# A change to a kernel

A Trainium2 kernel in raw Bass for eight cores. Each change is traced through the code before it is run; then its result is given, and at the end why.

## The inputs

From the reference program:

~~~python
D_MODEL = 1024
BATCH = 4
SEQ = 4096
DEPTH = 1
HEAD_DIM = 64
HEADS_PER_GROUP = 8
DILATION_GROUPS = ((128, 1), (512, 4), (2048, 16))
N_GROUPS = len(DILATION_GROUPS)
ATTN_QKV_WIDTH = N_GROUPS * HEADS_PER_GROUP * HEAD_DIM
ATTN_OUT_WIDTH = HEADS_PER_GROUP * HEAD_DIM
BAND_BLOCK = 128
ROPE_THETA = 10000.0
LRU_WIDTH = 1024
LRU_BLOCKS = 16
LRU_BLOCK_WIDTH = LRU_WIDTH // LRU_BLOCKS
CONV_WIDTH = 4
LRU_C = 8.0
N_BRANCHES = 2
SPLIT_SIZES = (ATTN_QKV_WIDTH, ATTN_QKV_WIDTH, ATTN_QKV_WIDTH, ATTN_OUT_WIDTH,
               LRU_WIDTH, LRU_WIDTH, N_BRANCHES * D_MODEL)
IN_WIDTH = sum(SPLIT_SIZES)
SPLIT_POINTS = [int(v) for v in np.cumsum(SPLIT_SIZES)[:-1]]
DEEPNORM_ALPHA = (2.0 * DEPTH) ** 0.25
DEEPNORM_BETA = (8.0 * DEPTH) ** -0.25
LN_EPS = 1e-5
NEG_INF = -1e30
def setup_inputs(seed: int = 0) -> dict:
    key = jax.random.key(seed)
    ks = jax.random.split(key, 16)
    L, D = DEPTH, D_MODEL
    x = jax.random.normal(ks[0], (BATCH, SEQ, D), jnp.float32)
    w_in = jax.random.normal(ks[1], (L, D, IN_WIDTH), jnp.float32) * D ** -0.5
    v_lo, v_hi = 2 * ATTN_QKV_WIDTH, 3 * ATTN_QKV_WIDTH
    col_scale = jnp.ones((IN_WIDTH,), jnp.float32).at[v_lo:v_hi].set(DEEPNORM_BETA)
    w_in = w_in * col_scale
    b_in = 0.02 * jax.random.normal(ks[2], (L, IN_WIDTH), jnp.float32)
    conv_w = jax.random.normal(ks[3], (L, CONV_WIDTH, LRU_WIDTH), jnp.float32) * CONV_WIDTH ** -0.5
    conv_b = 0.02 * jax.random.normal(ks[4], (L, LRU_WIDTH), jnp.float32)
    lru_wr = jax.random.normal(ks[5], (L, LRU_BLOCKS, LRU_BLOCK_WIDTH, LRU_BLOCK_WIDTH), jnp.float32) * LRU_BLOCK_WIDTH ** -0.5
    lru_br = 0.02 * jax.random.normal(ks[6], (L, LRU_WIDTH), jnp.float32)
    lru_wi = jax.random.normal(ks[7], (L, LRU_BLOCKS, LRU_BLOCK_WIDTH, LRU_BLOCK_WIDTH), jnp.float32) * LRU_BLOCK_WIDTH ** -0.5
    lru_bi = 0.02 * jax.random.normal(ks[8], (L, LRU_WIDTH), jnp.float32)
    a_c = jax.random.uniform(ks[9], (L, LRU_WIDTH), jnp.float32, 0.9, 0.999)
    a0 = a_c ** (1.0 / LRU_C)
    lru_lambda = jnp.log(a0) - jnp.log1p(-a0)
    w_attn_proj = jax.random.normal(ks[10], (L, ATTN_OUT_WIDTH, D), jnp.float32) * ATTN_OUT_WIDTH ** -0.5 * DEEPNORM_BETA
    w_lru_proj = jax.random.normal(ks[11], (L, LRU_WIDTH, D), jnp.float32) * LRU_WIDTH ** -0.5 * DEEPNORM_BETA
    w_out = jax.random.normal(ks[12], (L, D, D), jnp.float32) * D ** -0.5 * DEEPNORM_BETA
    b_out = 0.02 * jax.random.normal(ks[13], (L, D), jnp.float32)
    ln_gain = 1.0 + 0.02 * jax.random.normal(ks[14], (L, D), jnp.float32)
    ln_bias = 0.02 * jax.random.normal(ks[15], (L, D), jnp.float32)
    return {"x": x, "w_in": w_in, "b_in": b_in, "conv_w": conv_w, "conv_b": conv_b,
            "lru_wr": lru_wr, "lru_br": lru_br, "lru_wi": lru_wi, "lru_bi": lru_bi,
            "lru_lambda": lru_lambda, "w_attn_proj": w_attn_proj, "w_lru_proj": w_lru_proj,
            "w_out": w_out, "b_out": b_out, "ln_gain": ln_gain, "ln_bias": ln_bias}
~~~

## The kernel

This version passes the check below. Parts that the changes do not touch are left out, as marked.

~~~python
import contextlib
import numpy as np
import concourse.bass as bass
import concourse.mybir as mybir
from concourse.bass_utils import run_bass_kernel_spmd
F32 = mybir.dt.float32
BF16 = mybir.dt.bfloat16
AF = mybir.ActivationFunctionType
ALU = mybir.AluOpType
NT = 2048
ALPHA = 2.0 ** 0.25
LN_EPS = 1e-5
DILS = (1, 4, 16)
C_BIN, C_CW, C_CB, C_BR, C_BI, C_LAM, C_FLAG, C_ONE, C_MHALF, NCST = 0, 72, 104, 112, 120, 128, 136, 137, 138, 140
D_HBIN, D_HBR, D_HBI, D_HSC, D_SC1, D_FBU, D_TMP, NCST2 = 0, 72, 80, 88, 96, 104, 112, 128
B_ID, B_PM, B_ONES, B_M, B_MH = 0, 128, 256, 320, 576
def gview(ap, d, j):
    if d == 1:
        return ap[:, 512 * j:512 * j + 512]
    if d == 4:
        return ap.rearrange("p (m r) -> p r m", r=4)[:, j, :]
    return ap.rearrange("p (m r) -> p r m", r=16)[:, 4 * j:4 * j + 4, :]
def dstview(buf, d, j):
    if d == 1:
        return buf[:, 512 * j:512 * j + 512]
    if d == 4:
        return buf.rearrange("p (r m) -> p r m", r=4)[:, :, 128 * j:128 * j + 128]
    return buf.rearrange("p (r m) -> p r m", r=16)[:, :, 32 * j:32 * j + 32]
def srcview(flat, d):
    if d == 1:
        return flat
    return flat.rearrange("p (m r) -> p r m", r=d)
def like(flat, ref):
    sh = ref.shape
    if len(sh) == 2:
        return flat
    return flat.rearrange("p (a b) -> p a b", a=sh[1])
GROUP_HALO = {1: 128, 4: 512, 16: 2048}
def kind_tiles(kind, d):
    out = [("m", 512 * j, 512) for j in range(4)]
    if kind in ("k", "v"):
        if d == 16:
            out += [("h", 512 * j, 512) for j in range(4)]
        else:
            out.append(("h", 2048 - GROUP_HALO[d], GROUP_HALO[d]))
    return out
def key_tiles(d):
    return [(s, kt) for s in range(d) for kt in range(-1, 16 // d)]
WORDER = []
# ... lines 50 to 59 left out
def build():
    nc = bass.Bass("TRN2", target_bir_lowering=False)
    dt = lambda name, shape, kind="ExternalInput": nc.dram_tensor(name, shape, F32, kind=kind).ap()
    xT_d = dt("xT", [8, 128, 4096])
    xres_d = dt("xres", [16, 128, 1024])
    win_d = dt("win", [72, 128, 1024])
    cst_d = dt("cst", [128, NCST])
    cb_d = dt("cb", [128, 1024])
    tab_d = dt("tab", [4, 128, 2048])
    bd_d = dt("bd", [2, 128, 1024])
# ... lines 70 to 74 left out
    with contextlib.ExitStack() as st:
        sem = lambda name: st.enter_context(nc.semaphore(name))
        sb = lambda name, shape, dtp: st.enter_context(nc.sbuf_tensor("s_" + name, shape, dtp))
        ps = lambda name, shape, dtp: st.enter_context(nc.psum_tensor(name, shape, dtp))
        XT = sb("XT", [128, 8 * 4096], BF16)
        XTv = XT[:].rearrange("p (k t) -> p k t", k=8)
        AG = sb("AG", [128, 4 * NT], BF16)
        AGv = AG[:].rearrange("p (k t) -> p k t", k=4)
        cst = sb("cst", [128, NCST], F32)
        cst2 = sb("cst2", [128, NCST2], F32)
        CB = sb("CB", [128, 704], BF16)
        wst = [sb("wst%d" % i, [128, 1024], F32) for i in range(2)]
        ARENA_F = 29952
        arena = sb("arena", [128, ARENA_F], F32)
        wbf = [arena[:, ARENA_F - 1536 + 512 * i:ARENA_F - 1024 + 512 * i].bitcast(BF16) for i in range(3)]
        pA = [ps("pA%d" % i, [128, 512], F32) for i in range(2)]
        pB = ps("pB", [128, 512], F32)
        pS = [ps("pS%d" % i, [128, 512], F32) for i in range(2)]
# ... lines 93 to 96 left out
        SBANK = [pS[0], pS[1], pA[0], pA[1]]
        XYSET = [(pX, pY), (pB, pT32)]
        P4 = [pA[0], pA[1], pX, pY]
        class Carver:
            def __init__(self, off=0):
                self.off = off
            def f32(self, n):
                a = arena[:, self.off:self.off + n]
                self.off += n
                assert self.off <= ARENA_F, self.off
                return a
            def bf16(self, n):
                return self.f32(n // 2).bitcast(BF16)
        col = lambda c: cst[:, c:c + 1]
        col2 = lambda c: cst2[:, c:c + 1]
        ident = CB[:, B_ID:B_ID + 128]
        permm = CB[:, B_PM:B_PM + 128]
        ones64 = CB[:, B_ONES:B_ONES + 64]
        maskM = CB[:, B_M:B_M + 256]
        maskH = CB[:, B_MH:B_MH + 128]
        xmain = lambda kc: XTv[:, kc, 2048:4096]
        xhalo = lambda kc: XTv[:, kc, 0:2048]
        cv = Carver()
        tabs = [cv.f32(2048) for _ in range(4)]
        accX = cv.f32(2048)
        accY = cv.f32(2048)
        QTP = [cv.bf16(2048) for _ in range(2)]
        KT = cv.bf16(4096)
        KTm = KT[:, 2048:4096]
        VK = cv.bf16(4096)
# ... lines 127 to 129 left out
        NPS = 6
        PT = [[cv.bf16(256) for _ in range(NPS)] for _ in range(2)]
        sgz = cv.f32(512)
        sgt = cv.f32(512)
        SG = cv.bf16(2048)
        fin = KT.bitcast(F32)
        VTN = cv.bf16(4096)
        cv = Carver()
        HG = cv.bf16(8 * NT)
        HGv = HG.rearrange("p (k t) -> p k t", k=8)
        UO = 8
# ... lines 141 to 152 left out
        BDR = cv.bf16(1024)
        BDI = cv.bf16(1024)
        DG = cv.bf16(4 * 128)
        hinit = cv.f32(2)
        WG = lambda i: XTv[:, i // 2, 1024 * (i % 2):1024 * (i % 2) + 1024]
        WAP = As[0].bitcast(BF16)
        WLP = [Ms[0].bitcast(BF16), ICs[0].bitcast(BF16)]
        WO = [As[1].bitcast(BF16), Ms[1].bitcast(BF16)]
        cv.off = us_mark
        MG1 = cv.bf16(8 * 512)
        MGv = [ICs[1].bitcast(BF16).rearrange("p (k t) -> p k t", k=8), MG1.rearrange("p (k t) -> p k t", k=8)]
        cv.off = ct_mark
        row = [cv.f32(1024) for _ in range(4)]
        bcb = [cv.f32(1024) for _ in range(3)]
        th = [[wst[i][:, 0:512], wst[i][:, 512:1024]] for i in range(2)]
        lnb = sb("lnb", [128, 2 * 24], F32)
        stats = [lnb[:, 24 * i:24 * i + 12] for i in range(2)]
        mv = [lnb[:, 24 * i + 12:24 * i + 24] for i in range(2)]
        YA, YB, OUT = [pX, pS[0]], [pY, pS[1]], [(pB[:, 0:512], pT32)]
        TAIL = [(pB[:, 0:512], pT32), (pA[0][:, 0:512], pA[1][:, 0:512]), (pX[:, 0:512], pY[:, 0:512]), (pS[0][:, 0:512], pS[1][:, 0:512])]
        d_wg = [sem("d_wg%d" % i) for i in range(8)]
        d_wap = sem("d_wap")
        d_wlp = sem("d_wlp")
        d_wo = sem("d_wo")
        AGf = AG[:].bitcast(F32)
        STAGE = [AGf[:, 1024 * i:1024 * i + 1024] for i in range(4)] + [wst[0][:], wst[1][:]]
        d_stage = [sem("d_stage%d" % i) for i in range(len(STAGE))]
        s_cast = {e: sem("s_cast_" + e) for e in ("act", "dve", "pool")}
        LOADS, of_slot, of_cast = [], [[] for _ in STAGE], {"act": 0, "dve": 0, "pool": 0}
        def plan_load(name, dram, dst, slot, eng):
            of_cast[eng] += 1
            LOADS.append((name, dram, dst, slot, eng, of_cast[eng], of_slot[slot][-1] if of_slot[slot] else None,
                          16 * (len(of_slot[slot]) + 1)))
            of_slot[slot].append(len(LOADS) - 1)
        plan_load("cb", cb_d[:, 0:704], CB[:], 4, "act")
        wc = xn = 0
        for j in (2, 3, 0, 1):
            if j == 0:
                for k in range(3):
                    plan_load(("w", k), win_d[WORDER[k]], wbf[k % 3], 4 + wc % 2, "act")
                    wc += 1
            for kc in range(8):
                plan_load(("x", j, kc), xT_d[kc, :, 1024 * j:1024 * j + 1024], XTv[:, kc, 1024 * j:1024 * j + 1024],
                          wc % 6, ("act", "dve", "pool")[xn % 3])
                wc += 1
                xn += 1
        for k in range(3, 56):
            if k == 42:
                plan_load(("bd", 0), bd_d[0], BDR, 4 + wc % 2, "act")
                plan_load(("bd", 1), bd_d[1], BDI, 4 + (wc + 1) % 2, "act")
                wc += 2
            plan_load(("w", k), win_d[WORDER[k]], wbf[k % 3], 4 + wc % 2, "act")
            wc += 1
        AT = {L[0]: i for i, L in enumerate(LOADS)}
        d_cst = sem("d_cst")
        d_tab = sem("d_tab")
        s_const = sem("s_const")
        s_lam = sem("s_lam")
        s_pj = sem("s_pj")
        s_ev = sem("s_ev")
# ... lines 213 to 226 left out
        s_lp = sem("s_lp")
# ... lines 228 to 242 left out
        s_zp = sem("s_zp")
# ... lines 244 to 247 left out
        s_gA = sem("s_gA")
        s_gB = sem("s_gB")
# ... lines 250 to 268 left out
        NCONST = 5
        N_PJ, N_ROPE = 208, 168
        UNITS = [(ch, hf) for ch in range(8) for hf in range(2)]
        NU = len(UNITS)
        NSTEP = 4 * NU + 12
        WDONE = []
# ... lines 275 to 281 left out
        ATT_END = [(s_pj, N_PJ), (s_ev, N_PJ), (s_rope, N_ROPE), (s_S, 552), (s_ex, 552), (s_pv, 192), (s_acc, 96), (s_fin, 12),
                   (s_sg, 16), (s_t1, 120), (s_pm, 120), (s_tr, 72), (s_vk, 72)]
        LRU_END = [(s_lp, 64), (s_u, 64), (s_cv, 64), (s_c, 64), (s_gt, 128), (s_M, 64), (s_sq, 16), (s_ic, 64), (s_h, 64),
                   (s_zp, 32), (s_zt, 32), (s_hg, 32)]
        MRG_END = [(s_thA, 32), (s_thB, 32), (s_m1, 32), (s_m2, 32)]
        USE4, AT4 = [], {}
        seen = {"z": 0, "c": 0, "u": 0}
        for step in range(NSTEP):
# ... lines 290 to 301 left out
        FREE4 = {"z": s_zt, "c": s_c, "u": s_u}
        def sp_program(sp):
            sp.dma_start(out=cst[:], in_=cst_d[:, :]).then_inc(d_cst, 16)
            for name, dram, _, slot, _, _, prev, _ in LOADS:
                if name == ("w", 3):
                    for i in range(4):
                        sp.dma_start(out=tabs[i], in_=tab_d[i]).then_inc(d_tab, 16)
                if name == ("bd", 0):
                    for s_, v_ in ATT_END:
                        sp.wait_ge(s_, v_)
                if prev is not None:
                    sp.wait_ge(s_cast[LOADS[prev][4]], LOADS[prev][5])
                dst = STAGE[slot][:, 0:704] if name == "cb" else STAGE[slot]
                sp.dma_start(out=dst, in_=dram).then_inc(d_stage[slot], 16)
            for s_, v_ in LRU_END:
                sp.wait_ge(s_, v_)
            for tt in range(4):
                sp.dma_start(out=row[tt], in_=xres_d[tt]).then_inc(d_row[tt], 16)
            for i in range(3):
                sp.dma_start(out=bcb[i], in_=bc_d[i]).then_inc(d_bc[i], 16)
            for tt in range(16):
                sp.wait_ge(s_yo, tt + 1)
                sp.dma_start(out=y_d[tt], in_=row[tt % 4]).then_inc(d_y[tt % 4], 16)
                if tt + 4 < 16:
                    sp.wait_ge(d_y[tt % 4], 16 * (tt // 4 + 1))
                    sp.dma_start(out=row[tt % 4], in_=xres_d[tt + 4]).then_inc(d_row[tt % 4], 16)
            for i in range(4):
                sp.wait_ge(d_y[i], 16 * 4)
        def pe_program(pe):
            xt_ready = set()
            def wait_x(lo, hi):
                for j in range(lo // 1024, (hi - 1) // 1024 + 1):
                    if j in xt_ready:
                        continue
                    xt_ready.add(j)
                    top = {}
                    for kc in range(8):
                        L = LOADS[AT[("x", j, kc)]]
                        top[L[4]] = L[5]
                    for e, v in top.items():
                        pe.wait_ge(s_cast[e], v)
            def wait_w(k):
                pe.wait_ge(s_cast["act"], LOADS[AT[("w", k)]][5])
            def mm8(dst, w, mov):
                for kc in range(8):
                    ins = pe.matmul(dst, lhsT=w[:, 128 * kc:128 * kc + 128], rhs=mov(kc), start=(kc == 0), stop=(kc == 7))
                return ins
            n = k = rope = unit = quarter = tr = e0 = pv0 = vk = 0
            pend = None
            def permute(i, cols, at):
                pe.wait_ge(s_ev, at + 1)
                if i:
                    pe.wait_ge(s_t2, i)
                if quarter:
                    pe.wait_ge(s_acc, 2 * quarter)
                pe.matmul(pB[:, 0:cols], lhsT=permm, rhs=kn[i % 2][:, 0:cols], start=True, stop=True).then_inc(s_pm, 1)
            for pair in range(4):
                for kind, g in [("s", 0)] + [(q, g) for g in range(3) for q in "kqv"]:
                    d = DILS[g]
                    nb = 16 // d
                    wait_w(k)
                    for half, c0, cols in kind_tiles(kind, d):
                        mov = xmain if half == "m" else xhalo
                        off = 2048 if half == "m" else 0
                        wait_x(off + c0, off + c0 + cols)
                        if n >= 2:
                            pe.wait_ge(s_ev, n - 1)
                        mm8(pA[n % 2][:, 0:cols], wbf[k % 3], lambda kc: mov(kc)[:, c0:c0 + cols]).then_inc(s_pj, 1)
                        if pend is not None:
                            permute(*pend)
                            pend = None
# ... lines 373 to 379 left out
                    VM, VH = VTN[:, 2048:4096], VTN[:, 0:2048]
# ... lines 381 to 451 left out
            def bank4(use):
                q = AT4[use]
                if q >= 4:
                    kind, i = USE4[q - 4]
                    pe.wait_ge(FREE4[kind], i + 1)
                return P4[q % 4]
            for step in range(NSTEP):
                for _ in range(2):
                    pe.matmul(pS[1][:, 0:512], lhsT=ident, rhs=XTv[:, 0, 2048:2560], start=True, stop=True)
                t = step - 3
                if 0 <= t < 4 * NU:
                    ch = UNITS[t // 4][0]
                    if t == 0:
                        pe.wait_ge(s_cast["act"], LOADS[AT[("bd", 1)]][5])
                    pe.wait_ge(s_c, t + 1)
                    if t:
                        pe.wait_ge(s_th, t)
                    pe.matmul(pB[:, 0:512], lhsT=BDR[:, 128 * ch:128 * ch + 128], rhs=Ct[t % 3][:], start=True, stop=True).then_inc(s_gt, 1)
                    if t:
                        pe.wait_ge(s_ti, t)
                    pe.matmul(pS[0][:, 0:512], lhsT=BDI[:, 128 * ch:128 * ch + 128], rhs=Ct[t % 3][:], start=True, stop=True).then_inc(s_gt, 1)
                for v in range(NU):
                    j = step - (4 * v + 7)
                    if 0 <= j < 4 and UNITS[v][1] == 1:
                        ch = UNITS[v][0]
                        kz = 55 if ch == 7 else 42 + 2 * ch
                        if j == 0:
                            wait_w(kz)
                        bank = bank4(("z", zi))
                        mm8(bank[:, 0:512], wbf[kz % 3], lambda kc: xmain(kc)[:, 512 * j:512 * j + 512]).then_inc(s_zp, 1)
                        zi += 1
                t = step - 1
                if 0 <= t < 4 * NU:
# ... lines 485 to 495 left out
                if t < 4 * NU:
# ... lines 497 to 499 left out
                    if j == 0 and hf == 0:
                        wait_w(ku)
                    bank = bank4(("u", t))
                    lo = 2048 * hf + 512 * j
                    mm8(bank[:, 0:512], wbf[ku % 3], lambda kc: XTv[:, kc, lo:lo + 512]).then_inc(s_lp, 1)
            def output(tt, banks, freed):
                for hf in range(2):
                    pe.wait_ge(s_mg, 8 * (tt // 4) + 8)
                    if tt == 0:
                        pe.wait_ge(d_wo, 16 * 8)
                    if freed:
                        pe.wait_ge(s_ysum, freed)
                    for kc in range(8):
                        ins = pe.matmul(banks[hf], lhsT=MGv[(tt // 4) % 2][:, kc, 128 * (tt % 4):128 * (tt % 4) + 128],
                                        rhs=WO[kc // 4][:, 1024 * (kc % 4) + 512 * hf:1024 * (kc % 4) + 512 * hf + 512],
                                        start=(kc == 0), stop=(kc == 7))
                    ins.then_inc(s_o, 1)
# ... lines 517 to 522 left out
            for j in range(4):
                sl = slice(512 * j, 512 * j + 512)
                for dc in range(8):
                    if j == 0:
                        pe.wait_ge(d_wg[dc], 32)
                    if t:
                        pe.wait_ge(s_thA, t)
                    mm8(pA[0][:, 0:512], WG(2 * dc), lambda kc: xmain(kc)[:, sl]).then_inc(s_gA, 1)
                    if t:
                        pe.wait_ge(s_thB, t)
                    mm8(pA[1][:, 0:512], WG(2 * dc + 1), lambda kc: xmain(kc)[:, sl]).then_inc(s_gB, 1)
                    if t >= 2:
                        pe.wait_ge(s_m1, t - 1)
                    if t == 0:
# ... lines 537 to 555 left out
            for s_, v_ in MRG_END:
                pe.wait_ge(s_, v_)
            for i in range(4):
                output(12 + i, TAIL[i], 24 if i == 0 else 0)
        def act_program(act):
            def cast(name):
                _, _, dst, slot, _, _, _, landed = LOADS[AT[name]]
                act.wait_ge(d_stage[slot], landed)
                src = STAGE[slot][:, 0:704] if name == "cb" else STAGE[slot]
                act.activation(out=dst, in_=src, func=AF.Identity).then_inc(s_cast["act"], 1)
            def cast_w(k):
                s_, v_ = WDONE[k - 3]
                act.wait_ge(s_, v_)
                cast(("w", k))
            for L in LOADS[:AT[("w", 3)]]:
                if L[4] == "act":
                    cast(L[0])
            act.wait_ge(d_cst, 16)
            act.activation(out=cst2[:, D_TMP:D_TMP + 8], in_=cst[:, C_LAM:C_LAM + 8], func=AF.Exp, scale=-1.0).then_inc(s_lam, 1)
            act.wait_ge(s_lam, 1)
            act.activation(out=cst2[:, D_TMP + 8:D_TMP + 16], in_=cst2[:, D_TMP:D_TMP + 8], func=AF.Ln, bias=col(C_ONE),
# ... lines 577 to 579 left out
            for pair in range(4):
                for kind, g in [("s", 0)] + [(q, g) for g in range(3) for q in "kqv"]:
                    d = DILS[g]
                    nb = 16 // d
                    c = WORDER[k]
                    if k >= 1:
                        cast_w(k + 2)
                    for half, c0, cols in kind_tiles(kind, d):
                        act.wait_ge(s_pj, n + 1)
                        src = pA[n % 2][:, 0:cols]
                        if kind == "s":
                            if sg:
                                act.wait_ge(s_sg, sg)
                            act.activation(out=sgz[:], in_=src, func=AF.Identity, bias=col(C_BIN + c), scale=1.0).then_inc(s_sgz, 1)
                            act.activation(out=sgt[:], in_=src, func=AF.Tanh, bias=col2(D_HBIN + c), scale=0.5).then_inc(s_ev, 1)
                            sg += 1
                        elif kind == "v":
# ... lines 597 to 626 left out
                    unit += 1
            for s_, v_ in ATT_END:
                act.wait_ge(s_, v_)
            cast(("bd", 0))
            cast(("bd", 1))
            zi = 0
            for step in range(NSTEP):
                t = step - 3
                if 0 <= t < 4 * NU:
# ... lines 636 to 646 left out
                    if t >= 8:
                        act.wait_ge(s_h, t - 7)
                    act.activation(out=As[hf][:, sl], in_=thr[:], func=AF.Exp, bias=col2(D_HSC + ch), scale=col2(D_HSC + ch)).then_inc(s_A, 1)
                    act.activation(out=Ms[hf][:, sl], in_=thr[:], func=AF.Exp, bias=col2(D_SC1 + ch), scale=col2(D_SC1 + ch)).then_inc(s_M, 1)
                for v in range(NU):
                    ch, hf = UNITS[v]
                    if step == 4 * v + 6:
                        act.wait_ge(s_M, 4 * v + 4)
                        act.activation(out=Ms[hf][:], in_=Ms[hf][:], func=AF.Sqrt, bias=col(C_ONE), scale=-1.0).then_inc(s_sq, 1)
                        if hf == 1 and ch < 7:
                            cast_w(42 + 2 * ch + 1)
                    j = step - (4 * v + 7)
                    if 0 <= j < 4 and hf == 1:
                        c2, zk = 48 + ch, j % 2
                        act.wait_ge(s_zp, zi + 1)
                        bank = P4[AT4[("z", zi)] % 4]
                        if zi >= 2:
                            act.wait_ge(s_hg, zi - 1)
                        act.activation(out=zb[zk][:], in_=bank[:, 0:512], func=AF.Identity, bias=col(C_BIN + c2), scale=1.0).then_inc(s_z, 1)
                        act.activation(out=thb[zk][:], in_=bank[:, 0:512], func=AF.Tanh, bias=col2(D_HBIN + c2), scale=0.5).then_inc(s_zt, 1)
                        zi += 1
                t = step
                if t < 4 * NU and t % 8 == 0 and t:
                    cast_w(39 + 2 * UNITS[t // 4][0] + 1)
            for t in range(32):
                dc = t % 8
                act.wait_ge(s_gA, t + 1)
                if t >= 2:
                    act.wait_ge(s_mg, t - 1)
                act.activation(out=th[0][t % 2], in_=pA[0][:, 0:512], func=AF.Tanh, bias=col2(D_HBIN + 56 + dc), scale=0.5).then_inc(s_thA, 1)
                act.wait_ge(s_gB, t + 1)
                act.activation(out=th[1][t % 2], in_=pA[1][:, 0:512], func=AF.Tanh, bias=col2(D_HBIN + 64 + dc), scale=0.5).then_inc(s_thB, 1)
        def dve_program(dve):
            def cast(name):
                _, _, dst, slot, _, _, _, landed = LOADS[AT[name]]
                dve.wait_ge(d_stage[slot], landed)
                dve.tensor_copy(out=dst, in_=STAGE[slot]).then_inc(s_cast["dve"], 1)
            for L in LOADS[:AT[("w", 3)]]:
                if L[4] == "dve":
                    cast(L[0])
            dve.wait_ge(d_cst, 16)
            ts = lambda lo, hi, src, f: dve.tensor_scalar(out=cst2[:, lo:hi], in0=src, scalar1=f, scalar2=None, op0=ALU.mult)
            ts(D_HBIN, D_HBIN + 72, cst[:, C_BIN:C_BIN + 72], 0.5).then_inc(s_const, 1)
# ... lines 690 to 694 left out
            dve.memset(QTP[0][64:128, :], 0.0).then_inc(s_qz, 1)
            dve.memset(QTP[1][0:64, :], 0.0).then_inc(s_qz, 1)
            dve.wait_ge(s_const, NCONST)
            dve.wait_ge(d_tab, 64)
            rope = unit = adds = sg = tr = pv0 = S0 = acc = fins = 0
            for pair in range(4):
                for kind, g in [("s", 0)] + [(q, g) for g in range(3) for q in "kqv"]:
                    d = DILS[g]
                    nb = 16 // d
                    if kind == "s":
                        for j in range(4):
                            dve.wait_ge(s_ev, 52 * pair + j + 1)
                            dve.wait_ge(s_sgz, sg + 1)
                            if fins:
# ... lines 709 to 712 left out
                    elif kind in ("k", "q"):
                        for half, c0, cols in kind_tiles(kind, d):
# ... lines 715 to 723 left out
                                dsts = [(KT[:, 0:512].rearrange("p (r m) -> p r m", r=4), 0, 128)]
                            else:
                                dsts = [(KT[:, 0:128], 0, 128)]
                            dve.wait_ge(s_pm, rope + 1)
                            if adds:
                                dve.wait_ge(s_rope, adds)
                            dve.tensor_tensor(out=t2[:, 0:cols], in0=pB[:, 0:cols], in1=stab, op=ALU.mult).then_inc(s_t2, 1)
                            dve.wait_ge(s_t1, rope + 1)
                            dve.wait_ge(s_t2, rope + 1)
                            if S0:
                                dve.wait_ge(s_S, S0)
# ... lines 735 to 772 left out
                dve.tensor_tensor(out=fin, in0=fin, in1=accX, op=ALU.mult).then_inc(s_fin, 1)
                dve.wait_ge(s_fin, fins + 2)
                dve.wait_ge(s_sg, sg)
                if pair == 0:
                    for e in ("act", "dve", "pool"):
                        dve.wait_ge(s_cast[e], max(L[5] for L in LOADS[:AT[("w", 3)]] if L[4] == e))
                dve.scalar_tensor_tensor(out=AGv[:, pair, :], in0=fin, scalar=0.5, in1=SG, op0=ALU.mult, op1=ALU.mult).then_inc(s_fin, 1)
                fins += 3
            for s_, v_ in ATT_END:
                dve.wait_ge(s_, v_)
            mains = hinits = tails = 0
            for step in range(NSTEP):
                for v in range(NU):
                    ch, hf = UNITS[v]
# ... lines 787 to 870 left out
            def residual(tt):
                x = row[tt % 4]
                dve.wait_ge(d_row[tt % 4], 16 * (tt // 4 + 1))
                dve.wait_ge(d_bc[0], 16)
                dve.scalar_tensor_tensor(out=x, in0=x, scalar=ALPHA, in1=bcb[0], op0=ALU.mult, op1=ALU.add).then_inc(s_xb, 1)
# ... lines 876 to 891 left out
            def normalise(tt):
                x, m = row[tt % 4], mv[tt % 2]
                dve.wait_ge(s_ysum, 2 * tt + 2)
                dve.wait_ge(s_ag, tt + 1)
                dve.wait_ge(d_bc[1], 16)
                dve.scalar_tensor_tensor(out=x, in0=x, scalar=m[:, 0:1], in1=bcb[1], op0=ALU.subtract, op1=ALU.mult).then_inc(s_yg, 1)
                dve.wait_ge(s_rs, tt + 1)
                dve.wait_ge(s_yg, tt + 1)
                dve.wait_ge(d_bc[2], 16)
                dve.scalar_tensor_tensor(out=x, in0=x, scalar=m[:, 3:4], in1=bcb[2], op0=ALU.mult, op1=ALU.add).then_inc(s_yo, 1)
# ... lines 902 to 928 left out
                if tt < 15:
                    residual(tt + 1)
        def pool_program(pool):
            def cast(name):
                _, _, dst, slot, _, _, _, landed = LOADS[AT[name]]
                pool.wait_ge(d_stage[slot], landed)
                pool.tensor_copy(out=dst, in_=STAGE[slot]).then_inc(s_cast["pool"], 1)
            for L in LOADS[:AT[("w", 3)]]:
                if L[4] == "pool":
                    cast(L[0])
            pool.wait_ge(d_tab, 64)
            rope = n = 0
            for pair in range(4):
                for kind, g in [("s", 0)] + [(q, g) for g in range(3) for q in "kqv"]:
                    d = DILS[g]
                    for half, c0, cols in kind_tiles(kind, d):
                        if kind in ("k", "q"):
                            ctab = tabs[0 if half == "m" else 2][:, c0:c0 + cols]
                            pool.wait_ge(s_ev, n + 1)
                            if rope >= 2:
                                r2 = rope - 1
                                adds = 0
                                for i, q in enumerate(ROPE_ADDS[:r2]):
                                    adds += q
                                pool.wait_ge(s_rope, adds)
                            pool.tensor_tensor(out=t1[rope % 2][:, 0:cols], in0=kn[rope % 2][:, 0:cols], in1=ctab, op=ALU.mult).then_inc(s_t1, 1)
                            rope += 1
                        n += 1
            pool.wait_ge(s_lp, 60)
            for dc in range(8):
                pool.dma_start(out=WG(2 * dc), in_=win_d[56 + dc]).then_inc(d_wg[dc], 16)
                pool.dma_start(out=WG(2 * dc + 1), in_=win_d[64 + dc]).then_inc(d_wg[dc], 16)
            pool.wait_ge(s_h, 60)
            for kc in range(4):
                pool.dma_start(out=WAP[:, 1024 * kc:1024 * kc + 1024], in_=wap_d[kc]).then_inc(d_wap, 16)
            for kc in range(8):
                pool.dma_start(out=WLP[kc // 4][:, 1024 * (kc % 4):1024 * (kc % 4) + 1024], in_=wlp_d[kc]).then_inc(d_wlp, 16)
            pool.wait_ge(s_h, 64)
            for kc in range(8):
                pool.dma_start(out=WO[kc // 4][:, 1024 * (kc % 4):1024 * (kc % 4) + 1024], in_=wo_d[kc]).then_inc(d_wo, 16)
            for tt in range(16):
                m = mv[tt % 2]
                pool.wait_ge(s_ve, tt + 1)
                if tt >= 2:
                    pool.wait_ge(s_yo, tt - 1)
                pool.tensor_tensor(out=m[:, 3:4], in0=m[:, 2:3], in1=col(C_MHALF), op=ALU.pow).then_inc(s_rs, 1)
        ROPE_ADDS = []
# ... lines 976 to 980 left out
            def _(e):
                sp_program(e)
            @block.tensor
            def _(e):
                pe_program(e)
            @block.scalar
            def _(e):
                act_program(e)
            @block.vector
            def _(e):
                dve_program(e)
            @block.gpsimd
            def _(e):
                pool_program(e)
    return nc
def _rope_tables(pos0):
    half = 32
    inv_freq = (10000.0 ** (-np.arange(half, dtype=np.float32) / half)).astype(np.float32)
    pos = np.arange(pos0, pos0 + 2048, dtype=np.float32)
    ang = pos[None, :] * inv_freq[:, None]
    cos = np.cos(ang).astype(np.float32)
    sin = np.sin(ang).astype(np.float32)
    p = np.arange(128)
    i = p % 32
    sign = np.where((p % 64) < 32, -1.0, 1.0).astype(np.float32)
    return cos[i], sin[i] * sign[:, None]
def _consts_bf(flag):
    cb = np.zeros((128, 1024), np.float32)
# ... lines 1009 to 1017 left out
    NEG = -1000.0
    cur = np.where(k <= q, 0.0, NEG).astype(np.float32)
    prev = np.where(k >= q, 0.0, NEG).astype(np.float32)
# ... lines 1021 to 1024 left out
_NC_CACHE = {}
def kernel(x, w_in, b_in, conv_w, conv_b, lru_wr, lru_br, lru_wi, lru_bi, lru_lambda,
# ... lines 1027 to 1029 left out
    W = f(w_in)[0]
    win_l = f(W.reshape(8, 128, 72, 128).transpose(2, 1, 0, 3).reshape(72, 128, 1024))
    colmaj = lambda v, n: f(np.asarray(v, np.float32).reshape(n, 128).T)
    bd = np.zeros((2, 8, 128, 128), np.float32)
    for t, wsrc in enumerate((f(lru_wr)[0], f(lru_wi)[0])):
        for ch in range(8):
# ... lines 1036 to 1045 left out
    for c in range(8):
        b, half = c // 2, c % 2
# ... lines 1048 to 1050 left out
        xT = np.concatenate([xh.T, xm.T], axis=1)
        cst = np.zeros((128, NCST), np.float32)
        cst[:, C_BIN:C_BIN + 72] = colmaj(f(b_in)[0], 72)
        for ch in range(8):
# ... lines 1055 to 1063 left out
        cm, sm = _rope_tables(half * 2048)
        chh, shh = _rope_tables(0)
        in_maps.append({
            "xT": f(xT.reshape(8, 128, 4096)),
            "xres": f(xm.reshape(16, 128, 1024)),
            "win": win_l,
            "cst": cst,
# ... lines 1071 to 1083 left out
        b, half = c // 2, c % 2
# ... lines 1085 to 1087 left out
~~~

## The check

Each version is built for the chip and then run in the instruction-level simulator with its race detector on. The run must end, and the outputs must be finite and agree with the reference within bounds. A version can fail by a data race, a semaphore race, a deadlock, NaN or inf, wrong values, a read of memory that it has not written, or a refusal by the build. The simulator fills memory that was never written with NaN and refuses most reads of bytes that still belong to an earlier tile. The race detector takes semaphore waits and drains, with what follows from them, as order. Queue order serves between TensorE's matmuls and transposes, except in the row-tile case below; on another engine it does not order a compute instruction's write after an earlier compute instruction's read, whatever the distance. It also counts as data races, when nothing orders them, two engines on one PSUM bank and 32-partition quadrant, reads included; two matmuls from different row tiles of one tiling mode into one bank and quadrant; and two Pool instructions in which different Q7 cores both read or both write the same 16 partitions, the cores being counted from each operand's start partition. A wait on an engine's compute instruction covers its earlier compute instructions. Most reads of SBUF or PSUM bytes last written under another tensor's name are refused, padding included.

## Change 1, to the kernel above

~~~diff
--- before.py
+++ after.py
@@ -77,16 +77,17 @@
         sb = lambda name, shape, dtp: st.enter_context(nc.sbuf_tensor("s_" + name, shape, dtp))
         ps = lambda name, shape, dtp: st.enter_context(nc.psum_tensor(name, shape, dtp))
         XT = sb("XT", [128, 8 * 4096], BF16)
-        XTv = XT[:].rearrange("p (k t) -> p k t", k=8)
+        XTv = XT[:].rearrange("p (t k c) -> p t k c", t=8, k=8)
         AG = sb("AG", [128, 4 * NT], BF16)
         AGv = AG[:].rearrange("p (k t) -> p k t", k=4)
         cst = sb("cst", [128, NCST], F32)
         cst2 = sb("cst2", [128, NCST2], F32)
         CB = sb("CB", [128, 704], BF16)
-        wst = [sb("wst%d" % i, [128, 1024], F32) for i in range(2)]
-        ARENA_F = 29952
+        NW = 6
+        wbfs = sb("wbf", [128, NW * 1024], BF16)
+        wbf = [wbfs[:, 1024 * i:1024 * i + 1024] for i in range(NW)]
+        ARENA_F = 28688
         arena = sb("arena", [128, ARENA_F], F32)
-        wbf = [arena[:, ARENA_F - 1536 + 512 * i:ARENA_F - 1024 + 512 * i].bitcast(BF16) for i in range(3)]
         pA = [ps("pA%d" % i, [128, 512], F32) for i in range(2)]
         pB = ps("pB", [128, 512], F32)
         pS = [ps("pS%d" % i, [128, 512], F32) for i in range(2)]
@@ -114,8 +115,7 @@
         ones64 = CB[:, B_ONES:B_ONES + 64]
         maskM = CB[:, B_M:B_M + 256]
         maskH = CB[:, B_MH:B_MH + 128]
-        xmain = lambda kc: XTv[:, kc, 2048:4096]
-        xhalo = lambda kc: XTv[:, kc, 0:2048]
+        xcols = lambda kc, lo, cols: XTv[:, lo // 512, kc, lo % 512:lo % 512 + cols]
         cv = Carver()
         tabs = [cv.f32(2048) for _ in range(4)]
         accX = cv.f32(2048)
@@ -154,7 +154,7 @@
         BDI = cv.bf16(1024)
         DG = cv.bf16(4 * 128)
         hinit = cv.f32(2)
-        WG = lambda i: XTv[:, i // 2, 1024 * (i % 2):1024 * (i % 2) + 1024]
+        WG = lambda i: XT[:, 1024 * i:1024 * i + 1024]
         WAP = As[0].bitcast(BF16)
         WLP = [Ms[0].bitcast(BF16), ICs[0].bitcast(BF16)]
         WO = [As[1].bitcast(BF16), Ms[1].bitcast(BF16)]
@@ -163,8 +163,8 @@
         MGv = [ICs[1].bitcast(BF16).rearrange("p (k t) -> p k t", k=8), MG1.rearrange("p (k t) -> p k t", k=8)]
         cv.off = ct_mark
         row = [cv.f32(1024) for _ in range(4)]
-        bcb = [cv.f32(1024) for _ in range(3)]
-        th = [[wst[i][:, 0:512], wst[i][:, 512:1024]] for i in range(2)]
+        bcb = [cv.f32(1024), cv.f32(1024), wbfs[:, 4096:6144].bitcast(F32)]
+        th = [[wbf[2 * h + i].bitcast(F32) for i in range(2)] for h in range(2)]
         lnb = sb("lnb", [128, 2 * 24], F32)
         stats = [lnb[:, 24 * i:24 * i + 12] for i in range(2)]
         mv = [lnb[:, 24 * i + 12:24 * i + 24] for i in range(2)]
@@ -174,38 +174,14 @@
         d_wap = sem("d_wap")
         d_wlp = sem("d_wlp")
         d_wo = sem("d_wo")
-        AGf = AG[:].bitcast(F32)
-        STAGE = [AGf[:, 1024 * i:1024 * i + 1024] for i in range(4)] + [wst[0][:], wst[1][:]]
-        d_stage = [sem("d_stage%d" % i) for i in range(len(STAGE))]
-        s_cast = {e: sem("s_cast_" + e) for e in ("act", "dve", "pool")}
-        LOADS, of_slot, of_cast = [], [[] for _ in STAGE], {"act": 0, "dve": 0, "pool": 0}
-        def plan_load(name, dram, dst, slot, eng):
-            of_cast[eng] += 1
-            LOADS.append((name, dram, dst, slot, eng, of_cast[eng], of_slot[slot][-1] if of_slot[slot] else None,
-                          16 * (len(of_slot[slot]) + 1)))
-            of_slot[slot].append(len(LOADS) - 1)
-        plan_load("cb", cb_d[:, 0:704], CB[:], 4, "act")
-        wc = xn = 0
-        for j in (2, 3, 0, 1):
-            if j == 0:
-                for k in range(3):
-                    plan_load(("w", k), win_d[WORDER[k]], wbf[k % 3], 4 + wc % 2, "act")
-                    wc += 1
-            for kc in range(8):
-                plan_load(("x", j, kc), xT_d[kc, :, 1024 * j:1024 * j + 1024], XTv[:, kc, 1024 * j:1024 * j + 1024],
-                          wc % 6, ("act", "dve", "pool")[xn % 3])
-                wc += 1
-                xn += 1
-        for k in range(3, 56):
-            if k == 42:
-                plan_load(("bd", 0), bd_d[0], BDR, 4 + wc % 2, "act")
-                plan_load(("bd", 1), bd_d[1], BDI, 4 + (wc + 1) % 2, "act")
-                wc += 2
-            plan_load(("w", k), win_d[WORDER[k]], wbf[k % 3], 4 + wc % 2, "act")
-            wc += 1
-        AT = {L[0]: i for i, L in enumerate(LOADS)}
+        d_cb = sem("d_cb")
+        d_x = [sem("d_x%d" % i) for i in range(8)]
+        d_w = [sem("d_w%d" % i) for i in range(NW)]
+        d_bd = sem("d_bd")
+        XORDER = (4, 5, 6, 7, 3, 2, 1, 0)
         d_cst = sem("d_cst")
         d_tab = sem("d_tab")
+        d_tabh = sem("d_tabh")
         s_const = sem("s_const")
         s_lam = sem("s_lam")
         s_pj = sem("s_pj")
@@ -302,17 +278,11 @@
         FREE4 = {"z": s_zt, "c": s_c, "u": s_u}
         def sp_program(sp):
             sp.dma_start(out=cst[:], in_=cst_d[:, :]).then_inc(d_cst, 16)
-            for name, dram, _, slot, _, _, prev, _ in LOADS:
-                if name == ("w", 3):
-                    for i in range(4):
-                        sp.dma_start(out=tabs[i], in_=tab_d[i]).then_inc(d_tab, 16)
-                if name == ("bd", 0):
-                    for s_, v_ in ATT_END:
-                        sp.wait_ge(s_, v_)
-                if prev is not None:
-                    sp.wait_ge(s_cast[LOADS[prev][4]], LOADS[prev][5])
-                dst = STAGE[slot][:, 0:704] if name == "cb" else STAGE[slot]
-                sp.dma_start(out=dst, in_=dram).then_inc(d_stage[slot], 16)
+            for i in range(2):
+                sp.dma_start(out=tabs[i], in_=tab_d[i]).then_inc(d_tab, 16)
+            sp.wait_ge(d_x[XORDER[3]], 16)
+            for i in range(2, 4):
+                sp.dma_start(out=tabs[i], in_=tab_d[i]).then_inc(d_tabh, 16)
             for s_, v_ in LRU_END:
                 sp.wait_ge(s_, v_)
             for tt in range(4):
@@ -330,18 +300,12 @@
         def pe_program(pe):
             xt_ready = set()
             def wait_x(lo, hi):
-                for j in range(lo // 1024, (hi - 1) // 1024 + 1):
-                    if j in xt_ready:
-                        continue
-                    xt_ready.add(j)
-                    top = {}
-                    for kc in range(8):
-                        L = LOADS[AT[("x", j, kc)]]
-                        top[L[4]] = L[5]
-                    for e, v in top.items():
-                        pe.wait_ge(s_cast[e], v)
+                for j in range(lo // 512, (hi - 1) // 512 + 1):
+                    if j not in xt_ready:
+                        xt_ready.add(j)
+                        pe.wait_ge(d_x[j], 16)
             def wait_w(k):
-                pe.wait_ge(s_cast["act"], LOADS[AT[("w", k)]][5])
+                pe.wait_ge(d_w[k % NW], 16 * (k // NW + 1))
             def mm8(dst, w, mov):
                 for kc in range(8):
                     ins = pe.matmul(dst, lhsT=w[:, 128 * kc:128 * kc + 128], rhs=mov(kc), start=(kc == 0), stop=(kc == 7))
@@ -350,6 +314,8 @@
             pend = None
             def permute(i, cols, at):
                 pe.wait_ge(s_ev, at + 1)
+                if i == 0:
+                    pe.wait_ge(d_cb, 16)
                 if i:
                     pe.wait_ge(s_t2, i)
                 if quarter:
@@ -361,12 +327,11 @@
                     nb = 16 // d
                     wait_w(k)
                     for half, c0, cols in kind_tiles(kind, d):
-                        mov = xmain if half == "m" else xhalo
                         off = 2048 if half == "m" else 0
                         wait_x(off + c0, off + c0 + cols)
                         if n >= 2:
                             pe.wait_ge(s_ev, n - 1)
-                        mm8(pA[n % 2][:, 0:cols], wbf[k % 3], lambda kc: mov(kc)[:, c0:c0 + cols]).then_inc(s_pj, 1)
+                        mm8(pA[n % 2][:, 0:cols], wbf[k % NW], lambda kc: xcols(kc, off + c0, cols)).then_inc(s_pj, 1)
                         if pend is not None:
                             permute(*pend)
                             pend = None
@@ -457,12 +422,12 @@
                 return P4[q % 4]
             for step in range(NSTEP):
                 for _ in range(2):
-                    pe.matmul(pS[1][:, 0:512], lhsT=ident, rhs=XTv[:, 0, 2048:2560], start=True, stop=True)
+                    pe.matmul(pS[1][:, 0:512], lhsT=ident, rhs=XT[:, 16384:16896], start=True, stop=True)
                 t = step - 3
                 if 0 <= t < 4 * NU:
                     ch = UNITS[t // 4][0]
                     if t == 0:
-                        pe.wait_ge(s_cast["act"], LOADS[AT[("bd", 1)]][5])
+                        pe.wait_ge(d_bd, 32)
                     pe.wait_ge(s_c, t + 1)
                     if t:
                         pe.wait_ge(s_th, t)
@@ -478,7 +443,7 @@
                         if j == 0:
                             wait_w(kz)
                         bank = bank4(("z", zi))
-                        mm8(bank[:, 0:512], wbf[kz % 3], lambda kc: xmain(kc)[:, 512 * j:512 * j + 512]).then_inc(s_zp, 1)
+                        mm8(bank[:, 0:512], wbf[kz % NW], lambda kc: xcols(kc, 2048 + 512 * j, 512)).then_inc(s_zp, 1)
                         zi += 1
                 t = step - 1
                 if 0 <= t < 4 * NU:
@@ -501,7 +466,7 @@
                         wait_w(ku)
                     bank = bank4(("u", t))
                     lo = 2048 * hf + 512 * j
-                    mm8(bank[:, 0:512], wbf[ku % 3], lambda kc: XTv[:, kc, lo:lo + 512]).then_inc(s_lp, 1)
+                    mm8(bank[:, 0:512], wbf[ku % NW], lambda kc: xcols(kc, lo, 512)).then_inc(s_lp, 1)
             def output(tt, banks, freed):
                 for hf in range(2):
                     pe.wait_ge(s_mg, 8 * (tt // 4) + 8)
@@ -527,10 +492,10 @@
                         pe.wait_ge(d_wg[dc], 32)
                     if t:
                         pe.wait_ge(s_thA, t)
-                    mm8(pA[0][:, 0:512], WG(2 * dc), lambda kc: xmain(kc)[:, sl]).then_inc(s_gA, 1)
+                    mm8(pA[0][:, 0:512], WG(2 * dc), lambda kc: xcols(kc, 2048 + 512 * j, 512)).then_inc(s_gA, 1)
                     if t:
                         pe.wait_ge(s_thB, t)
-                    mm8(pA[1][:, 0:512], WG(2 * dc + 1), lambda kc: xmain(kc)[:, sl]).then_inc(s_gB, 1)
+                    mm8(pA[1][:, 0:512], WG(2 * dc + 1), lambda kc: xcols(kc, 2048 + 512 * j, 512)).then_inc(s_gB, 1)
                     if t >= 2:
                         pe.wait_ge(s_m1, t - 1)
                     if t == 0:
@@ -558,18 +523,6 @@
             for i in range(4):
                 output(12 + i, TAIL[i], 24 if i == 0 else 0)
         def act_program(act):
-            def cast(name):
-                _, _, dst, slot, _, _, _, landed = LOADS[AT[name]]
-                act.wait_ge(d_stage[slot], landed)
-                src = STAGE[slot][:, 0:704] if name == "cb" else STAGE[slot]
-                act.activation(out=dst, in_=src, func=AF.Identity).then_inc(s_cast["act"], 1)
-            def cast_w(k):
-                s_, v_ = WDONE[k - 3]
-                act.wait_ge(s_, v_)
-                cast(("w", k))
-            for L in LOADS[:AT[("w", 3)]]:
-                if L[4] == "act":
-                    cast(L[0])
             act.wait_ge(d_cst, 16)
             act.activation(out=cst2[:, D_TMP:D_TMP + 8], in_=cst[:, C_LAM:C_LAM + 8], func=AF.Exp, scale=-1.0).then_inc(s_lam, 1)
             act.wait_ge(s_lam, 1)
@@ -582,8 +535,6 @@
                     d = DILS[g]
                     nb = 16 // d
                     c = WORDER[k]
-                    if k >= 1:
-                        cast_w(k + 2)
                     for half, c0, cols in kind_tiles(kind, d):
                         act.wait_ge(s_pj, n + 1)
                         src = pA[n % 2][:, 0:cols]
@@ -627,8 +578,6 @@
                     unit += 1
             for s_, v_ in ATT_END:
                 act.wait_ge(s_, v_)
-            cast(("bd", 0))
-            cast(("bd", 1))
             zi = 0
             for step in range(NSTEP):
                 t = step - 3
@@ -653,8 +602,6 @@
                     if step == 4 * v + 6:
                         act.wait_ge(s_M, 4 * v + 4)
                         act.activation(out=Ms[hf][:], in_=Ms[hf][:], func=AF.Sqrt, bias=col(C_ONE), scale=-1.0).then_inc(s_sq, 1)
-                        if hf == 1 and ch < 7:
-                            cast_w(42 + 2 * ch + 1)
                     j = step - (4 * v + 7)
                     if 0 <= j < 4 and hf == 1:
                         c2, zk = 48 + ch, j % 2
@@ -665,9 +612,6 @@
                         act.activation(out=zb[zk][:], in_=bank[:, 0:512], func=AF.Identity, bias=col(C_BIN + c2), scale=1.0).then_inc(s_z, 1)
                         act.activation(out=thb[zk][:], in_=bank[:, 0:512], func=AF.Tanh, bias=col2(D_HBIN + c2), scale=0.5).then_inc(s_zt, 1)
                         zi += 1
-                t = step
-                if t < 4 * NU and t % 8 == 0 and t:
-                    cast_w(39 + 2 * UNITS[t // 4][0] + 1)
             for t in range(32):
                 dc = t % 8
                 act.wait_ge(s_gA, t + 1)
@@ -677,13 +621,6 @@
                 act.wait_ge(s_gB, t + 1)
                 act.activation(out=th[1][t % 2], in_=pA[1][:, 0:512], func=AF.Tanh, bias=col2(D_HBIN + 64 + dc), scale=0.5).then_inc(s_thB, 1)
         def dve_program(dve):
-            def cast(name):
-                _, _, dst, slot, _, _, _, landed = LOADS[AT[name]]
-                dve.wait_ge(d_stage[slot], landed)
-                dve.tensor_copy(out=dst, in_=STAGE[slot]).then_inc(s_cast["dve"], 1)
-            for L in LOADS[:AT[("w", 3)]]:
-                if L[4] == "dve":
-                    cast(L[0])
             dve.wait_ge(d_cst, 16)
             ts = lambda lo, hi, src, f: dve.tensor_scalar(out=cst2[:, lo:hi], in0=src, scalar1=f, scalar2=None, op0=ALU.mult)
             ts(D_HBIN, D_HBIN + 72, cst[:, C_BIN:C_BIN + 72], 0.5).then_inc(s_const, 1)
@@ -695,7 +632,6 @@
             dve.memset(QTP[0][64:128, :], 0.0).then_inc(s_qz, 1)
             dve.memset(QTP[1][0:64, :], 0.0).then_inc(s_qz, 1)
             dve.wait_ge(s_const, NCONST)
-            dve.wait_ge(d_tab, 64)
             rope = unit = adds = sg = tr = pv0 = S0 = acc = fins = 0
             for pair in range(4):
                 for kind, g in [("s", 0)] + [(q, g) for g in range(3) for q in "kqv"]:
@@ -724,6 +660,7 @@
                                 dsts = [(KT[:, 0:512].rearrange("p (r m) -> p r m", r=4), 0, 128)]
                             else:
                                 dsts = [(KT[:, 0:128], 0, 128)]
+                            dve.wait_ge(*((d_tab, 32) if half == "m" else (d_tabh, 32)))
                             dve.wait_ge(s_pm, rope + 1)
                             if adds:
                                 dve.wait_ge(s_rope, adds)
@@ -773,13 +710,11 @@
                 dve.tensor_tensor(out=fin, in0=fin, in1=accX, op=ALU.mult).then_inc(s_fin, 1)
                 dve.wait_ge(s_fin, fins + 2)
                 dve.wait_ge(s_sg, sg)
-                if pair == 0:
-                    for e in ("act", "dve", "pool"):
-                        dve.wait_ge(s_cast[e], max(L[5] for L in LOADS[:AT[("w", 3)]] if L[4] == e))
                 dve.scalar_tensor_tensor(out=AGv[:, pair, :], in0=fin, scalar=0.5, in1=SG, op0=ALU.mult, op1=ALU.mult).then_inc(s_fin, 1)
                 fins += 3
             for s_, v_ in ATT_END:
                 dve.wait_ge(s_, v_)
+            dve.wait_ge(d_cb, 16)
             mains = hinits = tails = 0
             for step in range(NSTEP):
                 for v in range(NU):
@@ -929,21 +864,28 @@
                 if tt < 15:
                     residual(tt + 1)
         def pool_program(pool):
-            def cast(name):
-                _, _, dst, slot, _, _, _, landed = LOADS[AT[name]]
-                pool.wait_ge(d_stage[slot], landed)
-                pool.tensor_copy(out=dst, in_=STAGE[slot]).then_inc(s_cast["pool"], 1)
-            for L in LOADS[:AT[("w", 3)]]:
-                if L[4] == "pool":
-                    cast(L[0])
-            pool.wait_ge(d_tab, 64)
-            rope = n = 0
+            def load_w(k):
+                if k >= NW:
+                    s_, v_ = WDONE[k - NW]
+                    pool.wait_ge(s_, v_)
+                pool.dma_start(out=wbf[k % NW], in_=win_d[WORDER[k]]).then_inc(d_w[k % NW], 16)
+            for i, t in enumerate(XORDER):
+                if i < NW:
+                    load_w(i)
+                pool.dma_start(out=XT[:, 4096 * t:4096 * t + 4096], in_=xT_d[t]).then_inc(d_x[t], 16)
+                if i == 0:
+                    pool.dma_start(out=CB[:], in_=cb_d[:, 0:704]).then_inc(d_cb, 16)
+            rope = n = k = 0
             for pair in range(4):
                 for kind, g in [("s", 0)] + [(q, g) for g in range(3) for q in "kqv"]:
                     d = DILS[g]
+                    if k + 4 >= NW:
+                        load_w(k + 4)
+                    k += 1
                     for half, c0, cols in kind_tiles(kind, d):
                         if kind in ("k", "q"):
                             ctab = tabs[0 if half == "m" else 2][:, c0:c0 + cols]
+                            pool.wait_ge(*((d_tab, 32) if half == "m" else (d_tabh, 32)))
                             pool.wait_ge(s_ev, n + 1)
                             if rope >= 2:
                                 r2 = rope - 1
@@ -954,6 +896,12 @@
                             pool.tensor_tensor(out=t1[rope % 2][:, 0:cols], in0=kn[rope % 2][:, 0:cols], in1=ctab, op=ALU.mult).then_inc(s_t1, 1)
                             rope += 1
                         n += 1
+            for s_, v_ in ATT_END:
+                pool.wait_ge(s_, v_)
+            pool.dma_start(out=BDR, in_=bd_d[0]).then_inc(d_bd, 16)
+            pool.dma_start(out=BDI, in_=bd_d[1]).then_inc(d_bd, 16)
+            for k in range(44, 56):
+                load_w(k)
             pool.wait_ge(s_lp, 60)
             for dc in range(8):
                 pool.dma_start(out=WG(2 * dc), in_=win_d[56 + dc]).then_inc(d_wg[dc], 16)
@@ -1064,7 +1012,7 @@
         cm, sm = _rope_tables(half * 2048)
         chh, shh = _rope_tables(0)
         in_maps.append({
-            "xT": f(xT.reshape(8, 128, 4096)),
+            "xT": f(xT.reshape(8, 128, 8, 512).transpose(2, 1, 0, 3).reshape(8, 128, 4096)),
             "xres": f(xm.reshape(16, 128, 1024)),
             "win": win_l,
             "cst": cst,
~~~

### Trace

1. The diff in order.
- `XTv` becomes `[p, t, k, c]`; `wst` goes; `wbfs` (6 slots) is a tensor of its own; `ARENA_F` drops to 28688.
- `xcols` replaces `xmain`/`xhalo`; `WG` becomes flat; `bcb[2]` and `th` move into `wbfs`.
- The staging plan and `s_cast` go; `d_cb`, `d_x[8]`, `d_w[6]`, `d_bd`, `d_tabh` come.
- SP issues only the constants, tables and tail. Table pair 2,3 comes after `d_x[7]`.
- PE: `wait_x`, `wait_w`, a `d_cb` wait in `permute`, new operands, dummy rhs, `d_bd`.
- ACT and DVE lose their casts. DVE gets per-half table waits and a `d_cb` wait, and loses the AG guard.
- Pool issues casting DMAs for X, W, CB and BD. Host `xT` is re-laid out.

2. Space, in bytes per partition: XT 65536, AG 16384, cst 560, cst2 512, CB 1408, wbfs 12288, arena 114752, lnb 192, in all 211632. The old total was 65536 + 16384 + 560 + 512 + 1408 + 8192 + 119808 + 192 = 212592. The usable size is about 208 KiB, so the new total fits with 960 bytes more room than before.

3. Does the smaller arena hold its carvings? Old attention and LRU carvings had to stay clear of the old `wbf` at 28416 and up, and 28688 exceeds that. The tail carving (`row`, `bcb`) had 29952 and now asks 1024 floats less. `ct_mark` is in left-out lines, so that exact sum cannot be formed; the carver's assert would show it, and nothing printed contradicts 28688.

4. X layout. The host array goes from `[1024, 4096]` to (kc, p, t, c), transposed to (t, p, kc, c), so row p of tile t holds element kc*512+c. The DMA puts tile t at `XT[:, 4096 * t:...]`, and `XTv` splits (t k c) likewise. `xcols(kc, 2048, 512)` gives t=4, columns 0..511. The d=1 halo has c0=1920, cols 128: t=3, columns 384..511. The d=4 halo has c0=1536: t=3, whole. The d=16 halo covers t=0..3. No request crosses a 512 boundary. In the last LRU unit lo=2048+1536 gives t=7. The layouts agree.

5. X arrival. `wait_x(1920, 2048)` gives j=3 only and waits `d_x[3]` at 16, which one DMA raises. The d=16 halo waits in pair 0 cover t=0..2, so all eight tiles are waited on before the LRU. The dummy `XT[:, 16384:16896]` is t=4, kc=0, by then landed.

6. DMA legality. All casting loads (f32 to bf16) go out on Pool, which the Trainium skill's DMA page requires; SP's remaining DMAs are f32 to f32, `bcb[2]` through its F32 view included.

7. Weight slots and semaphores. Pool issues k=0..5 at the start. Group k=2 issues load 6 after `WDONE[0]`, group 39 issues load 43 after `WDONE[37]`, then 44..55 follow. The body of `WDONE` is left out; the old code used `WDONE[k - 3]` as "the weight k-3 is finished with", so index k-6 is in range and names the earlier user of the new slot. For k=40: slot 4 has loads 4,10,16,22,28,34,40, seven, and the wait is 16*7=112. For k=55: slot 1, ten loads, 160. Can two loads on one semaphore mix their increments? Load k+6 is issued after PE finished k's matmuls, and PE waited on k's landing before those, so no second load is in flight.

8. Could Pool's in-order waits deadlock? Attention group k first waits on group k-2's projection, then makes t1 for group k. What PE needs from Pool to finish group k-2, loads and t1 of groups up to k-2, Pool has already issued. PE at group k needs load k, issued at Pool group k-4. In the LRU, use runs 40 (steps 0-7), 41 (8-15), 42 (11-14), 43 (16-23), 44 (19-22). Load 46 needs 40 finished; load 55 needs 49, finished at step 47, and is used from step 67. Loads 44 and 45 need 38 and 39, past already. The waits only look backward.

9. SP's `d_x[7]` wait is satisfied by Pool's unconditional start-up DMAs, so tables 2,3 always arrive. DVE and Pool wait `d_tab` or `d_tabh` at 32 by half; each counts exactly two DMAs of 16, so 32 means both are in. Pool's `ctab` and DVE's `stab` choose tables by the same `half`; the line choosing `stab` is left out.

10. CB. The first group is "s", whose matmuls read only weights and X; the first CB reader printed on PE is `permute` with i=0, which now waits `d_cb`. Later PE uses follow it in program order. DVE takes its own wait before the LRU, where the diagonal matrices are presumably made from `ident`; any earlier DVE use after PE's scores would follow PE's wait transitively. Some of those lines are left out.

11. Removed DVE guard on AG: it protected the staging slots in AG. Nothing writes AG before DVE's `AGv[:, pair, :]` now, so the guard has no object. Removed ACT casts: their `WDONE` waits protected `wbf` slots, now protected by Pool's waits; ACT still waits `s_pj`, `s_zp` and its others for what it reads.

12. BDR and BDI share the arena with the attention buffers. Pool waits all of `ATT_END` before both DMAs, including s_t1=120 and s_rope=168. PE waits `d_bd` at 32, two DMAs. The initial table DMAs to the arena were seen complete by Pool itself.

13. `WG`: i=0..15 covers `XT[:, 0:16384]`, tiles 0..3, the halo. Pool waits `s_lp` 60; units 0..14 are then done, and the last four uses have hf=1 and read tiles 4..7. Gate matmuls read tiles 4..7, and the dummies tile 4. No read of the halo remains.

14. `th` takes wbf[0..3], each 1024 bf16 seen as 512 f32, and `bcb[2]` takes wbf[4..5], 1024 f32. Final tenants: wbf[0]=54, [1]=55, [2]=50, [3]=51, [4]=52, [5]=53. ACT's first `th` write follows `s_gA` 1, a PE increment after all z and u matmuls in PE's in-order stream. SP writes `bcb[2]` after s_lp=64 and s_zp=32, so 52 and 53 have been read. The loads themselves were landed before those matmuls. The tensor name is `wbf` throughout, so a stale-name read does not arise.

15. Weighing. The riskiest new access is the reuse of `wbfs` by `th` and `bcb[2]`, closed by `act.wait_ge(s_gA, t + 1)` and by SP's `LRU_END` waits. Next is the six-deep weight ring, closed by `pool.wait_ge(s_, v_)` on `WDONE[k - NW]`. What remains open is only left-out text: the `WDONE` body, `ct_mark`, and hidden CB readers. The forecast is a pass.

Verdict before the run: it passes the check (chance of passing: 86 in 100).

### Result

The version passed the check. It also gave the right result on a Trainium2 chip.

## Why change 1 passed

A near version deadlocked:

~~~text
DeadlockException: Deadlock detected!
simulate(): machine quiescent with 5 timeline(s) still parked — deadlock:
  Core 0: PE waits for PL, PL waits for ACT, ACT waits for PE.
  Core 0: PE is stuck at I-714 (EventSemaphore, just before kernel.py:311): d_w0 (Sem120) is 16 and must be >= 32. PL I-16782 (DMACopy, kernel.py:871) would add 16, but comes 32 instructions after I-16750, where PL is stuck; 7 more instructions would add to it.
[cut]
~~~

From that version to this one:

~~~diff
--- before.py
+++ after.py
@@ -880,5 +880,5 @@
                 for kind, g in [("s", 0)] + [(q, g) for g in range(3) for q in "kqv"]:
                     d = DILS[g]
-                    if k >= 3:
+                    if k + 4 >= NW:
                         load_w(k + 4)
                     k += 1
~~~

The change replaces a three-slot weight ring filled by ACT casts with a six-slot ring filled by Pool, in three loops that must meet without a gap. The start-up loop issues `load_w(i)` for `i < NW`, loads 0 to 5. The group loop issues `load_w(k + 4)` under `if k + 4 >= NW:`, first true at k=2, so load 6 follows load 5, and group 39 issues load 43. The later loop takes 44 to 55.

The near version's guard, `if k >= 3:`, starts at load 7, so load 6 is never issued. PE's `wait_w(6)` asks `d_w[0]` for 16 * (6 // 6 + 1) = 32, while only load 0 has raised it. The message says so: `d_w0` is 16 and must be >= 32. Without load 6, slot 0 still has 12, 18, 24, 30, 36, 42, 48 and 54: the named DMACopy, likely load 12, plus the 7 more.

Pool cannot reach that copy: it waits for ACT, likely on `s_ev`; ACT waits for PE, likely on `s_pj`; PE waits for the missing load.

The rule comes from the code: `wait_w` counts loads per slot, so every index must be issued exactly once, before Pool blocks on work needing it.

The trace in hindsight. The forecast was right. Step 7 decided it: it has k=0..5 issued at the start, load 6 at group k=2, load 43 at group 39 and 44 to 55 after, which recount correctly and are what the near version broke. Step 8 adds that load k comes at Pool group k-4, before PE needs it. Steps 3, 7, 9, 10 and 15 leaned on left-out lines: `ct_mark`, the `WDONE` body, the choice of `stab`, and hidden CB readers (step 10 says "presumably"). The simulator pass finds no fault in those, and the chip run gave the right result. The space sum, 211632 against 212592 bytes, recounts.

To carry over. When a slot ring's depth changes and its loads are split between a start-up loop and a steady loop, check that the first index of the second follows the last of the first, and that each slot's count matches its waits.
